# Reworking the handover from the MLP up-projection to the down-projection: buffer placement, first-stage loads, spills and drains

A Trainium2 kernel in raw Bass, reviewed for correctness before it was run.

## The reference

~~~python
import math
import jax, jax.numpy as jnp
from jax import lax
import numpy as np
D_MODEL = 2048
BATCH = 1
SEQ = 512
DEPTH = 1
RNN_WIDTH = D_MODEL // 2
RNN_BLOCKS = 16
RNN_BLOCK_DIM = RNN_WIDTH // RNN_BLOCKS
CONV_WIDTH = 4
LRU_C = 8.0
N_HEADS = 8
HEAD_DIM = 128
ATTN_WIDTH = N_HEADS * HEAD_DIM
IDX_HEADS = 16
IDX_DIM = 64
INDEX_TOPK_MAX = 256
Q_BLOCK = 64
D_FF = 4 * D_MODEL
NORM_EPS = 1e-6
SPLITS = (RNN_WIDTH, RNN_WIDTH, ATTN_WIDTH, ATTN_WIDTH, ATTN_WIDTH,
          IDX_HEADS * IDX_DIM, IDX_DIM, IDX_HEADS, D_MODEL, D_MODEL)
D_IN = sum(SPLITS)
SPLIT_OFFSETS = tuple(int(o) for o in np.cumsum(SPLITS)[:-1])
kernel_name = 'hybrid_rglru_dsa_gated_block'
def rms_norm(x, g):
    xf = x.astype(jnp.float32)
    y = xf * lax.rsqrt(jnp.mean(xf * xf, axis=-1, keepdims=True) + NORM_EPS)
    return (y * g.astype(jnp.float32)).astype(x.dtype)
def causal_depthwise_conv(x, w, b):
    S = x.shape[1]
    xp = jnp.pad(x, ((0, 0), (CONV_WIDTH - 1, 0), (0, 0)))
    y = b
    for j in range(CONV_WIDTH):
        y = y + w[j] * xp[:, j:j + S]
    return y
def block_diag_linear(x, w, b):
    B, S, C = x.shape
    xb = x.reshape(B, S, RNN_BLOCKS, RNN_BLOCK_DIM)
    y = jnp.einsum('bsnd,nde->bsne', xb, w).reshape(B, S, C)
    return y + b
def rg_lru(x, w_r, b_r, w_i, b_i, lam):
    xf = x.astype(jnp.float32)
    r = jax.nn.sigmoid(block_diag_linear(xf, w_r.astype(jnp.float32), b_r.astype(jnp.float32)))
    i = jax.nn.sigmoid(block_diag_linear(xf, w_i.astype(jnp.float32), b_i.astype(jnp.float32)))
    log_a = -LRU_C * r * jax.nn.softplus(-lam.astype(jnp.float32))
    a = jnp.exp(log_a)
    mult = jnp.sqrt(-jnp.expm1(2.0 * log_a))
    u = mult * i * xf
    def combine(left, right):
        a1, b1 = left
        a2, b2 = right
        return a1 * a2, a2 * b1 + b2
    _, h = lax.associative_scan(combine, (a, u), axis=1)
    return h.astype(x.dtype)
def dsa_sparse_attention(q, k, v, iq, ik, iw, slopes):
    B, S = q.shape[0], q.shape[1]
    n_keys = S
    topk = min(INDEX_TOPK_MAX, n_keys // 4)
    n_blocks = S // Q_BLOCK
    key_pos = jnp.arange(S, dtype=jnp.int32)
    idx_scale = IDX_DIM ** -0.5
    w_scale = IDX_HEADS ** -0.5
    attn_scale = HEAD_DIM ** -0.5
    def one_block(blk):
        start = blk * Q_BLOCK
        qb = lax.dynamic_slice_in_dim(q, start, Q_BLOCK, axis=1)
        iqb = lax.dynamic_slice_in_dim(iq, start, Q_BLOCK, axis=1)
        iwb = lax.dynamic_slice_in_dim(iw, start, Q_BLOCK, axis=1)
        q_pos = start + jnp.arange(Q_BLOCK, dtype=jnp.int32)
        logits = jnp.einsum('bqhd,bsd->bqhs', iqb, ik).astype(jnp.float32) * idx_scale
        index_score = jnp.einsum('bqhs,bqh->bqs', jax.nn.relu(logits),
                                 iwb.astype(jnp.float32) * w_scale)
        causal = key_pos[None, :] <= q_pos[:, None]
        index_score = jnp.where(causal[None], index_score, -jnp.inf)
        _, sel = lax.top_k(index_score, topk)
        k_sel = jax.vmap(lambda kk, ii: kk[ii])(k, sel)
        v_sel = jax.vmap(lambda vv, ii: vv[ii])(v, sel)
        s = jnp.einsum('bqhd,bqkhd->bhqk', qb, k_sel).astype(jnp.float32) * attn_scale
        dist = (q_pos[None, :, None] - sel).astype(jnp.float32)
        s = s - slopes[None, :, None, None] * dist[:, None]
        valid = sel <= q_pos[None, :, None]
        s = jnp.where(valid[:, None], s, -jnp.inf)
        p = jax.nn.softmax(s, axis=-1).astype(v.dtype)
        o = jnp.einsum('bhqk,bqkhd->bqhd', p, v_sel)
        return o.reshape(B, Q_BLOCK, N_HEADS * HEAD_DIM)
    out = lax.map(one_block, jnp.arange(n_blocks, dtype=jnp.int32))
    return out.transpose(1, 0, 2, 3).reshape(B, S, N_HEADS * HEAD_DIM)
def setup_inputs(seed: int = 0) -> dict:
    key = jax.random.key(seed)
    ks = jax.random.split(key, 20)
    f32 = jnp.float32
    def nrm(k, shape, fan_in):
        return jax.random.normal(k, shape, f32) * (fan_in ** -0.5)
    x = jax.random.normal(ks[0], (BATCH, SEQ, D_MODEL), f32)
    norm_mix_g = 1.0 + 0.02 * jax.random.normal(ks[1], (DEPTH, D_MODEL), f32)
    w_in = nrm(ks[2], (DEPTH, D_MODEL, D_IN), D_MODEL)
    conv_w = nrm(ks[3], (DEPTH, CONV_WIDTH, RNN_WIDTH), CONV_WIDTH)
    conv_b = 0.02 * jax.random.normal(ks[4], (DEPTH, RNN_WIDTH), f32)
    w_rg_r = nrm(ks[5], (DEPTH, RNN_BLOCKS, RNN_BLOCK_DIM, RNN_BLOCK_DIM), RNN_BLOCK_DIM)
    b_rg_r = 0.02 * jax.random.normal(ks[6], (DEPTH, RNN_WIDTH), f32)
    w_rg_i = nrm(ks[7], (DEPTH, RNN_BLOCKS, RNN_BLOCK_DIM, RNN_BLOCK_DIM), RNN_BLOCK_DIM)
    b_rg_i = 0.02 * jax.random.normal(ks[8], (DEPTH, RNN_WIDTH), f32)
    u = jax.random.uniform(ks[9], (DEPTH, RNN_WIDTH), f32, 0.9, 0.999)
    a0 = u ** (1.0 / LRU_C)
    lru_lambda = jnp.log(a0) - jnp.log1p(-a0)
    w_branch_rnn = nrm(ks[10], (DEPTH, RNN_WIDTH, D_MODEL), RNN_WIDTH)
    w_branch_attn = nrm(ks[11], (DEPTH, ATTN_WIDTH, D_MODEL), ATTN_WIDTH)
    w_out = nrm(ks[12], (DEPTH, D_MODEL, D_MODEL), D_MODEL)
    norm_mlp_g = 1.0 + 0.02 * jax.random.normal(ks[13], (DEPTH, D_MODEL), f32)
    w_mlp_up = nrm(ks[14], (DEPTH, D_MODEL, D_FF), D_MODEL)
    w_mlp_down = nrm(ks[15], (DEPTH, D_FF, D_MODEL), D_FF)
    norm_final_g = 1.0 + 0.02 * jax.random.normal(ks[16], (D_MODEL,), f32)
    return {'x': x, 'norm_mix_g': norm_mix_g, 'w_in': w_in, 'conv_w': conv_w,
            'conv_b': conv_b, 'w_rg_r': w_rg_r, 'b_rg_r': b_rg_r, 'w_rg_i': w_rg_i,
            'b_rg_i': b_rg_i, 'lru_lambda': lru_lambda, 'w_branch_rnn': w_branch_rnn,
            'w_branch_attn': w_branch_attn, 'w_out': w_out, 'norm_mlp_g': norm_mlp_g,
            'w_mlp_up': w_mlp_up, 'w_mlp_down': w_mlp_down, 'norm_final_g': norm_final_g}
def reference(x, norm_mix_g, w_in, conv_w, conv_b, w_rg_r, b_rg_r, w_rg_i, b_rg_i,
              lru_lambda, w_branch_rnn, w_branch_attn, w_out, norm_mlp_g,
              w_mlp_up, w_mlp_down, norm_final_g):
    B, S, _ = x.shape
    slopes = 2.0 ** (-8.0 * jnp.arange(1, N_HEADS + 1, dtype=jnp.float32) / N_HEADS)
    h = x
    for l in range(DEPTH):
        u = rms_norm(h, norm_mix_g[l])
        proj = u @ w_in[l]
        (rx, rgate, q, k, v, iq, ik, iw, gate_a, gate_b) = jnp.split(proj, SPLIT_OFFSETS, axis=-1)
        xc = causal_depthwise_conv(rx, conv_w[l], conv_b[l])
        ya = rg_lru(xc, w_rg_r[l], b_rg_r[l], w_rg_i[l], b_rg_i[l], lru_lambda[l]) * jax.nn.gelu(rgate)
        yb = dsa_sparse_attention(q.reshape(B, S, N_HEADS, HEAD_DIM),
                                  k.reshape(B, S, N_HEADS, HEAD_DIM),
                                  v.reshape(B, S, N_HEADS, HEAD_DIM),
                                  iq.reshape(B, S, IDX_HEADS, IDX_DIM), ik, iw, slopes)
        mixed = (jax.nn.sigmoid(gate_a) * (ya @ w_branch_rnn[l])
                 + jax.nn.sigmoid(gate_b) * (yb @ w_branch_attn[l]))
        h = h + mixed @ w_out[l]
        u = rms_norm(h, norm_mlp_g[l])
        h = h + jnp.square(jax.nn.relu(u @ w_mlp_up[l])) @ w_mlp_down[l]
    return rms_norm(h, norm_final_g)
_drawn_inputs = setup_inputs
def setup_inputs(seed=0):
    import zlib
    import numpy as np
    out = dict(_drawn_inputs(seed))
    spreads = {}
    factors = {'b_rg_r': 48.384, 'b_rg_i': 36.994, 'norm_mlp_g': 3.154, 'norm_final_g': 8.465}
    for name, (base, spread) in spreads.items():
        noise = np.random.default_rng([zlib.crc32(name.encode()), seed]).standard_normal(out[name].shape)
        drawn = base * np.exp(spread * noise) if base else spread * noise
        out[name] = __import__('jax').numpy.asarray(drawn.astype(out[name].dtype))
    for name, factor in factors.items():
        out[name] = (out[name] * factor).astype(out[name].dtype)
    return out
~~~

## The kernel before

This version passed the check below.

Parts that the change does not touch are left out, as marked.

~~~python
import numpy as np
import concourse.bass as bass
from concourse import mybir
F32 = mybir.dt.float32
F32R = mybir.dt.float32r
ACT = mybir.ActivationFunctionType
ALU = mybir.AluOpType
AX = mybir.AxisListType
P = 128
S = 512
D = 2048
RNN = D // 2
HEADS = 8
HD = 128
IDX_HEADS = 16
IDX_DIM = 64
D_FF = 4 * D
TOPK = min(256, S // 4)
LRU_C = 8.0
EPS = 1e-6
TT = S // P
KD = D // P
KR = RNN // P
PAD = 4
RXW = S + PAD
C_RX, C_RG, C_Q, C_K, C_V = 0, RNN, 2 * RNN, 3 * RNN, 4 * RNN
C_IQ = 5 * RNN
C_IK = C_IQ + IDX_HEADS * IDX_DIM
C_GA = C_IK + IDX_DIM + IDX_HEADS
C_GB = C_GA + D
IKW = IDX_DIM + IDX_HEADS
U_IQRX = 1
U_RG = U_IQRX + 16
U_GA = U_RG + 8
U_WR = U_GA + 16
U_HD = U_WR + 8
U_GB = U_HD + 24
U_WO = U_GB + 24
U_ML = U_WO + 16
PAIRS = D_FF // 256
KP = KD // 2
GROUPS = PAIRS // 4
B_IQRX = 1
B_RG = B_IQRX + 16
B_GA = B_RG + 8
B_WR = B_GA + 16
B_HD = B_WR + 16
B_GB = B_HD + 24
B_WO = B_GB + 32
B_ML = B_WO + 16
PRODUCTS = ["A11 B11", "S1 T1", "S2 T2", "A12 B21", "S3 T3", "S4 B22", "A22 T4"]
AT = "ACABACA"
A11, S1, S2, A12, S3, S4, A22 = range(7)
NEG = -3.0e38
HALVES = [slice(0, IDX_DIM), slice(IDX_DIM, 2 * IDX_DIM)]
CHUNK_W = [P * (t + 1) for t in range(TT)]
CHUNK_O = [sum(CHUNK_W[:t]) for t in range(TT)]
PACKED = sum(CHUNK_W)
PR_GMLP, PR_CW, PR_CB, PR_BR, PR_BI, PR_LAM, PR_GMIX = 0, 16, 48, 56, 64, 72, 80
PR_ROWS = 96
LRU_DVE = ["conv0", "conv1", "conv2", "conv3", "asq", "var", "gated", "u", "scan", "y", "lo"]
LRU_ACT = ["r", "i", "a", "th", "mult", "hi"]
# ... lines 63 to 66 left out
class Semaphores:
    def __init__(self, nc):
        self.x_in = [nc.alloc_semaphore(f"x_in{t}") for t in range(TT)]
        self.diag_ok = nc.alloc_semaphore("diag_ok")
        self.rsb_t = nc.alloc_semaphore("rsb_t")
        self.rsb_ok = nc.alloc_semaphore("rsb_ok")
        self.rg_mul = nc.alloc_semaphore("rg_mul")
        self.ga_mul = nc.alloc_semaphore("ga_mul")
        self.ga_sig = nc.alloc_semaphore("ga_sig")
        self.gb_sig = nc.alloc_semaphore("gb_sig")
        self.kq_lo = nc.alloc_semaphore("kq_lo")
        self.ik_hi = nc.alloc_semaphore("ik_hi")
        self.ik_lo = nc.alloc_semaphore("ik_lo")
        self.iq_hi = nc.alloc_semaphore("iq_hi")
        self.kq_hi = nc.alloc_semaphore("kq_hi")
        self.fin_g = nc.alloc_semaphore("fin_g")
        self.fin_sum = nc.alloc_semaphore("fin_sum")
        self.par_in = nc.alloc_semaphore("par_in")
        self.g_in = nc.alloc_semaphore("g_in")
        self.ikd_in = nc.alloc_semaphore("ikd_in")
        self.bd_in = nc.alloc_semaphore("bd_in")
        self.h_in = nc.alloc_semaphore("h_in")
        self.out_st = nc.alloc_semaphore("out_st")
        self.ident_ok = nc.alloc_semaphore("ident_ok")
        self.zeros_ok = nc.alloc_semaphore("zeros_ok")
        self.mask_ok = nc.alloc_semaphore("mask_ok")
        self.par_t = nc.alloc_semaphore("par_t")
        self.par_ok = nc.alloc_semaphore("par_ok")
        self.lam_step = nc.alloc_semaphore("lam_step")
        self.x_ready = nc.alloc_semaphore("x_ready")
        self.ss_ready = nc.alloc_semaphore("ss_ready")
        self.rs_ready = nc.alloc_semaphore("rs_ready")
        self.feat_t = nc.alloc_semaphore("feat_t")
        self.feat_hi = nc.alloc_semaphore("feat_hi")
        self.feat_lo = nc.alloc_semaphore("feat_lo")
        self.hi_ready = nc.alloc_semaphore("hi_ready")
        self.lo_ready = nc.alloc_semaphore("lo_ready")
        self.quarter = nc.alloc_semaphore("quarter")
        self.drained = nc.alloc_semaphore("drained")
        self.iwt = nc.alloc_semaphore("iwt")
        self.iw_ok = nc.alloc_semaphore("iw_ok")
        self.idx_mm = nc.alloc_semaphore("idx_mm")
        self.relu_done = nc.alloc_semaphore("relu_done")
        self.acc_done = nc.alloc_semaphore("acc_done")
        self.topk_step = nc.alloc_semaphore("topk_step")
        self.sel_ok = nc.alloc_semaphore("sel_ok")
        self.lru_hi = nc.alloc_semaphore("lru_hi")
        self.lru_lo = nc.alloc_semaphore("lru_lo")
        self.lru_mm = nc.alloc_semaphore("lru_mm")
        self.lru_v = nc.alloc_semaphore("lru_v")
        self.lru_a = nc.alloc_semaphore("lru_a")
        self.scores_ready = nc.alloc_semaphore("scores_ready")
        self.biased = nc.alloc_semaphore("biased")
        self.negmax = nc.alloc_semaphore("negmax")
        self.exped = nc.alloc_semaphore("exped")
        self.recip = nc.alloc_semaphore("recip")
        self.normed = nc.alloc_semaphore("normed")
        self.p_t = nc.alloc_semaphore("p_t")
        self.pt_done = nc.alloc_semaphore("pt_done")
        self.v_t = nc.alloc_semaphore("v_t")
        self.vt_ok = nc.alloc_semaphore("vt_ok")
        self.av_ready = nc.alloc_semaphore("av_ready")
        self.yb_done = nc.alloc_semaphore("yb_done")
        self.yb_hi = nc.alloc_semaphore("yb_hi")
        self.yb_lo = nc.alloc_semaphore("yb_lo")
        self.mix_ok = nc.alloc_semaphore("mix_ok")
        self.mix_hi = nc.alloc_semaphore("mix_hi")
        self.mix_lo = nc.alloc_semaphore("mix_lo")
        self.h_sp = nc.alloc_semaphore("h_sp")
        self.hh_zero = nc.alloc_semaphore("hh_zero")
        self.h_acc = [nc.alloc_semaphore(f"h_acc{n}") for n in range(2)]
        self.ss2_ok = nc.alloc_semaphore("ss2_ok")
        self.rs2_ok = nc.alloc_semaphore("rs2_ok")
        self.st_t = nc.alloc_semaphore("st_t")
        self.st_raw = nc.alloc_semaphore("st_raw")
        self.st_add = nc.alloc_semaphore("st_add")
        self.st_hi = nc.alloc_semaphore("st_hi")
        self.st_lo = nc.alloc_semaphore("st_lo")
        self.up_a = [nc.alloc_semaphore(f"up_a{k}") for k in range(2)]
        self.up_b = [nc.alloc_semaphore(f"up_b{k}") for k in range(2)]
        self.up_add = nc.alloc_semaphore("up_add")
        self.up_hi = nc.alloc_semaphore("up_hi")
        self.up_lo = nc.alloc_semaphore("up_lo")
        self.up_mm = nc.alloc_semaphore("up_mm")
        self.up_snap = nc.alloc_semaphore("up_snap")
        self.up_part = nc.alloc_semaphore("up_part")
        self.up_c = nc.alloc_semaphore("up_c")
        self.up_relu = nc.alloc_semaphore("up_relu")
        self.up_sq = nc.alloc_semaphore("up_sq")
        self.hs_add = nc.alloc_semaphore("hs_add")
        self.hs_hi = nc.alloc_semaphore("hs_hi")
        self.hs_lo = nc.alloc_semaphore("hs_lo")
        self.hs_sph = [nc.alloc_semaphore(f"hs_sph{k}") for k in range(2)]
        self.hs_spl = [nc.alloc_semaphore(f"hs_spl{k}") for k in range(2)]
        self.dn_s = [nc.alloc_semaphore(f"dn_s{q}") for q in range(7)]
        self.dn_b11 = [nc.alloc_semaphore(f"dn_b11{k}") for k in range(2)]
        self.dn_b12 = [nc.alloc_semaphore(f"dn_b12{k}") for k in range(2)]
        self.dn_b21 = nc.alloc_semaphore("dn_b21")
        self.dn_b22 = nc.alloc_semaphore("dn_b22")
        self.dn_add = nc.alloc_semaphore("dn_add")
        self.dn_hi = nc.alloc_semaphore("dn_hi")
        self.dn_lo = nc.alloc_semaphore("dn_lo")
        self.dn_mm = nc.alloc_semaphore("dn_mm")
        self.dn_v = nc.alloc_semaphore("dn_v")
        self.dn_a = nc.alloc_semaphore("dn_a")
        self.dn_p = nc.alloc_semaphore("dn_p")
        self.fin_row = nc.alloc_semaphore("fin_row")
        self.fin_ss = nc.alloc_semaphore("fin_ss")
        self.fin_rs = nc.alloc_semaphore("fin_rs")
        self.fin_ok = nc.alloc_semaphore("fin_ok")
        self.fin_half = nc.alloc_semaphore("fin_half")
        self.raw_in = [nc.alloc_semaphore(f"raw_in{k}") for k in range(2)]
def hybrid_block(nc, x, g_mix, w_in, conv_w, conv_b, w_r, b_r, w_i, b_i, lam, w_br, w_ba, w_out,
                 g_mlp, w_up, w_down, g_fin, out):
    KB = 1024
    BASE = (nc.sbuf_base + 63) // 64 * 64
# ... lines 183 to 230 left out
    HALF = S // 2
# ... lines 232 to 238 left out
    def both_parts(k, j):
        return sums_near[k][:, j].rearrange("p c n -> p (c n)") if k in sums_near else ssum[k][:, :, j]
    up_a = [at("up_a0", 0, [P, 8, 256], F32), at("up_a1", 144, [P, 8, 256], F32)]
    up_b = [at("up_b0", 8, [P, 8, 256], F32), at("up_b1", 152, [P, 8, 256], F32)]
    up_e = at("up_e", 140, [P, 8, P], F32)
    ring = [24, 16, 160, 168, 176, 128, 32]
    uwhi = [at(f"uwhi{k}", ring[k], [P, 8, P], F32R) for k in range(4)]
    uwlo = [at(f"uwlo{k}", ring[k] + 4, [P, 8, P], F32R) for k in range(4)]
    up_out = at("up_out", 95, [P, 3, 2048], F32)
    c21 = at("c21", 79, [P, HALF], F32)
    snap = {n: at(f"snap_{n}", kb, [P, HALF], F32) for n, kb in (("P1", 71), ("U2", 94), ("U3", 47))}
    state_q = at("state_Q", 62, [P, 2, HALF], F32)
    h21 = at("h21", 46, [P, HALF], F32)
    hraw = hs[0]
    hhi = at("hhi", 197, [P, 7, HALF], F32R)
    hlo = at("hlo", 190, [P, 7, HALF], F32R)
    dhi = [at(f"dhi{k}", ring[k], [P, 2, S], F32R) for k in range(7)]
    dlo = [at(f"dlo{k}", ring[k] + 4, [P, 2, S], F32R) for k in range(7)]
    d11 = [at("d11_0", 0, [P, 4, S], F32), at("d11_1", 184, [P, 4, S], F32)]
    d12 = [at("d12_0", 8, [P, 4, S], F32), at("d12_1", 192, [P, 4, S], F32)]
    d21, d22 = at("d21", 72, [P, 4, S], F32), at("d22", 112, [P, 4, S], F32)
    dn_e = [at("dn_e0", 140, [P, 2, S], F32), at("dn_e1", 136, [P, 2, S], F32)]
    dn_at = [144, 152, 120, 64, 56, 48, 40]
    dsum = [at(f"dsum{q}", dn_at[q], [P, 2, 4, HALF], F32R) for q in range(7)]
    dshi, dslo = ([v[:, c] for v in dsum] for c in range(2))
    hh = at("hh", 80, [P, TT, D], F32)
    dn_tmp = [at(f"dn_tmp{r}", 200 + 2 * r, [P, S], F32) for r in range(2)]
    gfin = at("gfin", 184, [P, D], F32)
    finjunk = at("finjunk", 192, [P, 1024], F32)
    top = 204.0
    ident = at("ident", top, [P, P], F32)
    par = at("par", top + 0.5, [P, PR_ROWS], F32)
    par_rows = at("par_rows", R4 + 54.5, [PR_ROWS, P], F32)
    bd = at("bd", R4 + 52.5, [P, 2, 2, P], F32)
    iwq = at("iwq", top + 0.875, [P, TT - 1, IDX_HEADS], F32)
    small = at("small", top + 1.0625, [P, 128], F32)
    sp_t = at("sp_t", top + 1.5625, [P, 8, 8], F32)
# ... lines 276 to 287 left out
    stream = [nc.alloc_psum_tensor(f"stream{b}", [P, S], F32) for b in range(4)]
    aux = [nc.alloc_psum_tensor(f"aux{b}", [P, S], F32) for b in range(4)]
# ... lines 290 to 299 left out
    sums_d = nc.dram_tensor("sums_d", [GROUPS, 7, P, 2, 4, HALF], F32, kind="Internal").ap()
    h_d = nc.dram_tensor("h_d", [S, D], F32, kind="Internal").ap().rearrange("(t p) d -> p t d", p=P)
# ... lines 302 to 327 left out
    def dn_parts(g, n, hf):
# ... lines 329 to 331 left out
        return b11, b12, b21, b22, [b11, e, b11, b21, b12, b22, e]
    def dn_bank(n, j, r):
        return bank[4 * n + r] if AT[j] == "A" else bank[(2 if AT[j] == "B" else 3) + 4 * r]
    def dn_cols(n, half):
# ... lines 336 to 339 left out
    def _(sp):
# ... lines 341 to 374 left out
        def up_load(i, u, first):
# ... lines 376 to 385 left out
            sp.dma_start(up_b[k][:], w_up_k[:, 1, :, bass.ds(256 * i, 256)]).then_inc(s.up_b[k], 16)
        def spill(g, u):
            sp.wait_ge(s.hs_lo, 4 * g + u + 1)
            for c, v, sem in ((1, hlo, s.hs_spl), (0, hhi, s.hs_sph)):
                sp.dma_start(sums_d[bass.ds(g, 1), :, :, c, u].rearrange("a q p n -> p (a q) n"),
                             v[:].bitcast(F32)).then_inc(sem[u % 2], 16)
        def spilled(k, n):
            sp.wait_ge(s.hs_spl[k], 16 * n)
            sp.wait_ge(s.hs_sph[k], 16 * n)
        for u in range(4):
            if u == 3:
# ... lines 397 to 406 left out
        def load12(g, n):
            dn_load(d12[dn_buf(g, n)], s.dn_b12[dn_buf(g, n)], (g, n), 0, 1)
        def load21(g, n):
            dn_load(d21, s.dn_b21, (g, n), 1, 0)
        def load22(g, n):
            dn_load(d22, s.dn_b22, (g, n), 1, 1)
        def load_sums(g, q):
            sp.dma_start(dsum[q][:].bitcast(F32).rearrange("p c i n -> p (c i n)"),
                         sums_d[bass.ds(g, 1), q].rearrange("a p c i n -> (a p) (c i n)")).then_inc(s.dn_s[q], 16)
        sp.wait_ge(s.up_lo, 7 * 30 + 7)
        spill(GROUPS - 1, 1)
        load11(0, 0)
        load12(0, 0)
        sp.wait_ge(s.up_lo, 7 * 31 + 7)
        for k in range(2):
            spilled(k, 2)
        load_sums(0, 0)
        load_sums(0, 1)
        spill(GROUPS - 1, 2)
        sp.wait_ge(s.up_mm, 4 + 7 * PAIRS)
        load22(0, 0)
        sp.wait_ge(s.up_sq, 1 + 2 * PAIRS)
        load21(0, 0)
        load_sums(0, 2)
        sp.wait_ge(s.up_sq, 2 + 2 * PAIRS)
        load_sums(0, 3)
        load_sums(0, 4)
        sp.wait_ge(s.hs_add, 4 * PAIRS)
        load_sums(0, 5)
        load_sums(0, 6)
        def dn_loads(g, n, more, first=False):
            st = 2 * g + n
            if first:
                sp.wait_ge(s.dn_lo, 9)
                load11(0, 1)
                sp.wait_ge(s.dn_lo, 10)
                load12(0, 1)
                spill(GROUPS - 1, 3)
                sp.wait_ge(s.dn_lo, 12)
                load22(0, 1)
                load21(0, 1)
                for k in range(2):
                    spilled(k, PAIRS // 2)
                load11(1, 0)
                load12(1, 0)
                return
            sp.wait_ge(s.dn_lo, 14 * st + 9)
            load21(g + n, 1 - n)
            if more:
                load11(g + 1, n)
            sp.wait_ge(s.dn_lo, 14 * st + 10)
            if more:
                load12(g + 1, n)
            sp.wait_ge(s.dn_lo, 14 * st + 12)
            load22(g + n, 1 - n)
        def next_sums(g, q):
            sp.wait_ge(s.dn_mm, 7 + 28 * g + 14 + 2 * q + 2)
            load_sums(g + 1, q)
        def dn_group(g, more, first=False):
# ... lines 466 to 481 left out
    def _(pool):
# ... lines 483 to 514 left out
        for c in range(KR):
            pool.wait_ge(s.rsb_ok, 1)
            pool.wait_ge(s.drained, B_RG + c + 1)
            pool.tensor_tensor(rg[:, c], rg[:, c], rs_b[:], ALU.mult).then_inc(s.rg_mul, 1)
        def gate_mults(i):
            for c in range(4 * i, 4 * i + 4):
                pool.wait_ge(s.drained, B_GA + c + 1)
                pool.tensor_tensor(mix[:, c], mix[:, c], rs_b[:], ALU.mult).then_inc(s.ga_mul, 1)
        for i in range(1, 4):
# ... lines 524 to 529 left out
        for i in range(5):
            if i:
                pool.wait_ge(s.drained, B_WO + 4 * i)
            if i < 4:
                pool.dma_start(h[:, :, 512 * i:512 * i + 512], x_t[:, :, 512 * i:512 * i + 512]).then_inc(s.h_in, 16)
# ... lines 535 to 537 left out
        def hid_sums(i):
            pool.wait_ge(s.up_sq, 2 * i + 4)
            pool.tensor_tensor(hraw[:, S1], h21[:], hraw[:, A22], ALU.subtract).then_inc(s.hs_add, 1)
            pool.tensor_tensor(hraw[:, S3], hraw[:, A11], h21[:], ALU.subtract).then_inc(s.hs_add, 1)
            pool.wait_ge(s.hs_add, 4 * i + 1)
            pool.tensor_tensor(hraw[:, S2], hraw[:, S1], hraw[:, A11], ALU.subtract).then_inc(s.hs_add, 1)
            pool.wait_ge(s.hs_add, 4 * i + 3)
            pool.tensor_tensor(hraw[:, S4], hraw[:, S2], hraw[:, A12], ALU.add).then_inc(s.hs_add, 1)
        with pool.Fori(0, PAIRS) as i:
            hid_sums(i)
        pool.wait_ge(s.up_mm, 4 + 7 * PAIRS)
        pool.memset(hh[:, 2:4, dn_cols(1, 0)], 0.0).then_inc(s.hh_zero, 1)
        def add_h(n):
            pool.wait_ge(s.dn_v, 6 * n + 6)
            pool.wait_ge(s.dn_p, 2 + 8 * n + 8)
            for t, half in ((0, 0), (0, 1), (2, 1), (2, 0)):
                pool.dma_start(hh[:, t:t + 2, dn_cols(n, half)], h_d[:, t:t + 2, dn_cols(n, half)],
                               accum_op=ALU.add).then_inc(s.h_acc[n], 16)
        def dn_adds(g, n, first, last):
            e = 16 * g + 8 * n
            if not first:
                pool.wait_ge(s.h_acc[n], 16 * 4)
            for k, (t, j) in enumerate(((2, 1), (0, 2), (2, 4), (0, 5))):
                if last and k >= 2:
                    continue
                if first and k < 2:
                    pool.wait_ge(s.dn_a, 8 + e + 2 * k + 2)
                    pool.sem_inc(s.dn_p, 2)
                    if n == 0 and k == 1:
                        pool.wait_ge(s.hs_spl[1], 16 * (PAIRS // 2))
                        pool.wait_ge(s.hs_sph[1], 16 * (PAIRS // 2))
                        pool.sem_inc(s.dn_p, 2)
                    continue
                for r in range(2):
                    pool.wait_ge(s.dn_a, 8 + e + 2 * k + r + 1)
                    v = hh[:, t + r, dn_cols(n, 1)]
                    pool.tensor_tensor(v, v, dn_tmp[r][:], ALU.add).then_inc(s.dn_p, 1)
        dn_adds(0, 0, True, False)
        add_h(0)
        dn_adds(0, 1, True, False)
        add_h(1)
        with pool.Fori(1, GROUPS - 1) as g:
            dn_adds(g, 0, False, False)
            dn_adds(g, 1, False, False)
        dn_adds(GROUPS - 1, 0, False, False)
        pool.wait_ge(s.dn_lo, 14 * 14 + 8)
        pool.wait_ge(s.dn_add, 8 * 15)
        pool.dma_start(gfin[:], g_fin.rearrange("(a d) -> a d", a=1).broadcast_to([P, D])).then_inc(s.g_in, 16)
        dn_adds(GROUPS - 1, 1, False, True)
# ... lines 587 to 592 left out
    def _(act):
# ... lines 594 to 627 left out
        def keys():
            act.wait_ge(s.rsb_t, 1)
            nc.scalar.copy(rs_b[:], aux[1][:]).then_inc(s.rsb_ok, 1)
            act.wait_ge(s.drained, 1)
            act.dma_start(ikd[IDX_DIM:2 * IDX_DIM, :], ikw[0:IDX_DIM, :]).then_inc(s.ikd_in, 16)
            nc.scalar.copy(ikhi[0:IDX_DIM, :], ikw[0:IDX_DIM, :]).then_inc(s.ik_hi, 1)
# ... lines 634 to 670 left out
        for i in range(2):
# ... lines 672 to 675 left out
            for q in range(4):
                act.wait_ge(s.quarter, 4 * (U_RG + 3) + q + 1 + 16 * i)
                nc.scalar.copy(rg[:, 4 * i + q], stream[q][:]).then_inc(s.drained, 1)
        gelu(1)
        act.wait_ge(s.lam_step, 23)
# ... lines 681 to 685 left out
        for i in range(4):
# ... lines 687 to 713 left out
            for q in range(4):
                act.wait_ge(s.quarter, 4 * (U_GA + 3) + q + 1 + 16 * i)
                nc.scalar.copy(mix[:, 4 * i + q], stream[q][:]).then_inc(s.drained, 1)
        for i in range(4):
            next_hi(U_WR, 2, i, 0)
# ... lines 719 to 766 left out
        def gate_b(i, first, last):
# ... lines 768 to 782 left out
            for q in range(4):
                act.wait_ge(s.drained, B_GB + q + 1 + 8 * i)
                nc.scalar.activation(gb[:, q], gb[:, q], ACT.Sigmoid).then_inc(s.gb_sig, 1)
            next_hi(U_GB, 6, i, 4)
# ... lines 787 to 809 left out
        def squares(c, tiles=(0, 1, 2, 3), done=0):
            act.wait_ge(s.drained, B_WO + 4 * c + 4)
            for e, t in enumerate(tiles):
                if c or t:
# ... lines 814 to 831 left out
        def up_act(g, u, first, hooks={}):
# ... lines 833 to 837 left out
            for j in range(7):
                act.wait_ge(s.up_mm, n + j + 1)
                if j == 1 and not first:
                    act.wait_ge(s.up_c, 3 * i)
                    nc.scalar.copy(snap["U3"][:], a_old).then_inc(s.up_snap, 1)
                if j == 3 and not first:
                    nc.scalar.activation(c21[:], a_old, ACT.Relu).then_inc(s.up_snap, 1)
                if j == 4:
                    act.wait_ge(s.up_c, 3 * i + 1)
                    nc.scalar.copy(snap["P1"][:], a).then_inc(s.up_snap, 1)
                if j == 5:
                    act.wait_ge(s.up_c, 3 * i + 3)
                    nc.scalar.copy(state_q[:], c).then_inc(s.up_snap, 1)
                if j == 6:
                    act.wait_ge(s.up_c, 3 * i + 2)
                    nc.scalar.copy(snap["U2"][:], a).then_inc(s.up_snap, 1)
                if j in hooks:
# ... lines 855 to 869 left out
        def hid_relu(g, u):
            i = 4 * g + u - 1
            begun = not isinstance(i, int) or i >= 1
            act.wait_ge(s.up_c, 3 * i + 6)
            nc.scalar.activation(up_out[:, :, 0:HALF], up_out[:, :, 0:HALF], ACT.Relu).then_inc(s.up_relu, 1)
            act.wait_ge(s.up_snap, 5 * i + 5)
            if begun:
                act.wait_ge(s.hs_add, 4 * i)
            nc.scalar.activation(h21[:], c21[:], ACT.Square).then_inc(s.up_sq, 1)
        def hid_square(g, u):
            i = 4 * g + u - 1
            begun = not isinstance(i, int) or i >= 1
            act.wait_ge(s.up_relu, i + 1)
            if begun:
                act.wait_ge(s.hs_spl[u % 2], 32 * g + 16 * ((u - 2) // 2 + 1))
            nc.scalar.activation(hraw[:, 0:7:3], up_out[:, :, 0:HALF], ACT.Square).then_inc(s.up_sq, 1)
        def hid_hi(g, u):
            i = 4 * g + u - 1
            act.wait_ge(s.hs_add, 4 * i + 4)
            if not isinstance(i, int) or i >= 1:
                act.wait_ge(s.hs_sph[u % 2], 32 * g + 16 * ((u - 2) // 2 + 1))
            nc.scalar.copy(hhi[:], hraw[:]).then_inc(s.hs_hi, 1)
        def hook0():
# ... lines 893 to 910 left out
        def dn_out(g, n, j, begins=False):
            st = 2 * g + n
            k = {1: 0, 2: 1, 4: 2, 5: 3}[j]
            t = 0 if j in (2, 5) else 2
            scale = nrs2 if j in (2, 4) else rs2
            for r in range(2):
                if begins:
                    nc.scalar.activation(hh[:, t + r, dn_cols(n, 1)], dn_bank(n, j, r)[:], ACT.Copy,
                                         scale=scale[:, t + r:t + r + 1]).then_inc(s.dn_a, 1)
                    continue
                act.wait_ge(s.dn_p, 8 * st + 2 * k + r + 1)
                nc.scalar.activation(dn_tmp[r][:], dn_bank(n, j, r)[:], ACT.Copy,
                                     scale=scale[:, t + r:t + r + 1]).then_inc(s.dn_a, 1)
        def dn_act(g, n, first, last, begins=False):
            st = 2 * g + n
            for m in range(14):
                j, hf = m // 2, m % 2
                if first and m < 7:
                    act.wait_ge(s.up_mm, min(4 + 7 * PAIRS, 4 + 7 * PAIRS - 3 + m))
                else:
                    act.wait_ge(s.dn_mm, 14 * st + m + 1)
                if first and m == 1:
                    act.wait_ge(s.up_c, 3 * PAIRS)
                    nc.scalar.copy(snap["U3"][:], up_bank(3, 0)[:, 0:HALF]).then_inc(s.up_snap, 1)
                if first and m == 3:
                    nc.scalar.activation(c21[:], up_bank(3, 0)[:, 0:HALF], ACT.Relu).then_inc(s.up_snap, 1)
                if m == 2 and not first:
                    dn_out(g - 1 + n, 1 - n, 4)
# ... lines 939 to 947 left out
                elif j == 3:
                    act.wait_ge(s.dn_b21, 16 * st + 16)
                elif j == 5:
                    act.wait_ge(s.dn_b22, 16 * st + 16)
                else:
                    act.wait_ge(s.dn_add, 8 * st + {1: 0, 2: 2, 4: 4, 6: 6}[j] + hf + 1)
                nc.scalar.copy(dhi[m % 7][:], parts[j]).then_inc(s.dn_hi, 1)
                if first and m == 3:
                    hid_relu(GROUPS, 0)
                if first and m == 5:
                    hid_square(GROUPS, 0)
                if first and m == 7:
                    hid_hi(GROUPS, 0)
                if last and m == 11:
                    for t in range(TT):
                        act.wait_ge(s.dn_v, 6 * 15 + 2)
                        act.wait_ge(s.dn_p, 2 + 8 * 15)
                        if t:
                            act.wait_ge(s.fin_ss, t)
                        nc.scalar.activation(finjunk[:], hh[:, t, 0:1024], ACT.Square,
                                             accum_out=sq3[:, t, 0:1]).then_inc(s.fin_ss, 1)
# ... lines 969 to 1007 left out
    def _(dve):
        V = nc.vector
# ... lines 1010 to 1057 left out
        def keys():
            dve.wait_ge(s.rsb_ok, 1)
            dve.wait_ge(s.quarter, 4)
            V.tensor_tensor(ikw[0:IKW, :], aux[3][0:IKW, :], rs_b[0:IKW, :], ALU.mult).then_inc(s.drained, 1)
        def keys_lo():
            for k, src in enumerate((ikw, ikd)):
# ... lines 1064 to 1080 left out
        for i in range(2):
            for j in range(8):
# ... lines 1083 to 1087 left out
                if j == 3:
                    for q in range(4):
                        for e in range(2):
                            dve.wait_ge(s.iq_hi, 8 * i + 2 * q + e + 1)
                            ins = V.tensor_tensor(iq[HALVES[1 - e], q, e, P:S], stream[q][HALVES[e], P:S],
                                                  iq[HALVES[e], q, e, P:S].bitcast(F32), ALU.subtract)
                        ins.then_inc(s.drained, 1)
                for q in range(4):
                    if j == 7:
                        dve.wait_ge(s.quarter, 4 * (U_IQRX + 7) + q + 1 + 32 * i)
                        V.tensor_tensor(rx[:, 4 * i + q, PAD:RXW], stream[q][:], rs_b[:], ALU.mult).then_inc(s.drained, 1)
                    if j >= 4 and q < 3:
                        acc_step(i, 3 * (j - 4) + q)
# ... lines 1101 to 1282 left out
        def out_sums(i):
            dve.wait_ge(s.h_in, 16 * i + 16)
            for t in range(TT):
                v = h[:, t, 512 * i:512 * i + 512]
                dve.wait_ge(s.quarter, 4 * (U_WO + 3) + t + 1 + 16 * i)
                V.tensor_tensor(v, stream[t][:], v, ALU.add).then_inc(s.drained, 1)
        for i in range(4):
            for j in range(4):
# ... lines 1291 to 1337 left out
        def hid_out(i, u, j):
            dve.wait_ge(s.up_mm, 7 * i + 8 + j)
            dve.wait_ge(s.up_snap, 5 * i + {0: 1, 2: 4}[j])
            if j == 0:
                dve.wait_ge(s.up_sq, 2 * i + 2)
                if isinstance(i, int) and i == 0:
                    dve.wait_ge(s.ss2_ok, 16)
            parts = [(up_bank(u, 3), 0, snap["P1"], ALU.add)] if j == 0 else \
                [(up_bank(u, 5), 1, snap["U2"], ALU.subtract), (None, 2, snap["U3"], ALU.subtract)]
            for b, x, part, op in parts:
                left = b[:, 0:HALF] if b else state_q[:, 0]
                V.tensor_tensor(up_out[:, x, 0:HALF], left, part[:], op).then_inc(s.up_part, 1)
            for b, x, part, op in parts:
                right, v = b[:, HALF:S] if b else state_q[:, 1], up_out[:, x, 0:HALF]
                dve.wait_ge(s.up_part, 3 * i + x + 1)
                V.tensor_tensor(v, v, right, ALU.add).then_inc(s.up_c, 1)
        def hid_lo(i):
            dve.wait_ge(s.hs_hi, i + 1)
# ... lines 1356 to 1375 left out
        with dve.Fori(1, GROUPS) as g:
            for u in range(4):
                up_dve(g, u, False)
        def dn_sum(g, n, j, t, begins=False, rows=(0, 1)):
            scale = nrs2 if j in (2, 4) else rs2
            for r in rows:
                v = hh[:, t + r, dn_cols(n, 0 if j in (0, 3, 6) else 1)]
                if begins:
                    V.tensor_scalar(v, dn_bank(n, j, r)[:], scale[:, t + r:t + r + 1], None, ALU.mult).then_inc(s.dn_v, 1)
                    continue
                V.scalar_tensor_tensor(out=v, in0=dn_bank(n, j, r)[:], scalar=scale[:, t + r:t + r + 1], in1=v,
                                       op0=ALU.mult, op1=ALU.add).then_inc(s.dn_v, 1)
        def dn_dve(g, n, first, begins=False):
            st = 2 * g + n
            for m in range(14):
                j, hf = m // 2, m % 2
                b11, b12, b21, b22, parts = dn_parts(g, n, hf)
                def add(k, dst, x, y):
                    if k:
                        dve.wait_ge(s.dn_add, 8 * st + 2 * k + hf - 1)
                    V.tensor_tensor(dst, x, y, ALU.add).then_inc(s.dn_add, 1)
                if first and m in (0, 2):
                    hid_out(PAIRS - 1, 3, m)
                if m == 0 and not first:
                    dve.wait_ge(s.dn_mm, 14 * st + m + 1)
                    dn_sum(g - 1 + n, 1 - n, 3, 0)
                if m == 6 and not first:
                    dve.wait_ge(s.dn_mm, 14 * st + m + 1)
                    if begins:
                        dve.wait_ge(s.hh_zero, 1)
                    dn_sum(g - 1 + n, 1 - n, 6, 2, begins)
                if m == 8 and not first:
                    dve.wait_ge(s.dn_mm, 14 * st + m + 1)
                    if not begins:
                        dve.wait_ge(s.h_acc[n], 16 * 4)
                    dn_sum(g, n, 0, 0, begins)
                if j == 0:
# ... lines 1413 to 1416 left out
                    elif m == 0:
                        dve.wait_ge(s.up_lo, 7 * PAIRS)
                    if not first or m == 0:
                        add(0, dn_e[hf][:], b11, b12)
                if j == 1 and not first:
                    dve.wait_ge(s.dn_b22, 16 * st + 16)
                    dve.wait_ge(s.dn_lo, 14 * st + 1 + hf)
                    add(1, b11, dn_e[hf][:], b22)
                if first and m == 4:
                    dve.wait_ge(s.dn_mm, 7 + 2)
                    dn_sum(0, 0, 0, 0, True)
                    dve.wait_ge(s.dn_b22, 16)
                    for k in range(2):
                        dve.wait_ge(s.dn_lo, 1 + k)
                        dve.wait_ge(s.dn_add, 1 + k)
                        V.tensor_tensor(d11[0][:, 2 * k:2 * k + 2], dn_e[k][:], d22[:, 2 * k:2 * k + 2],
                                        ALU.add).then_inc(s.dn_add, 1)
                if j == 2:
                    add(2, b12, b12, b22)
                if j == 3:
                    dve.wait_ge(s.dn_b21, 16 * st + 16)
                    dve.wait_ge(s.dn_lo, 14 * st + 3 + hf)
                    add(3, dn_e[hf][:], b11, b21)
                dve.wait_ge(s.dn_hi, 14 * st + m + 1)
                V.tensor_tensor(dlo[m % 7][:], parts[j], dhi[m % 7][:].bitcast(F32), ALU.subtract).then_inc(s.dn_lo, 1)
                if first and m == 1:
                    dve.wait_ge(s.up_mm, 4 + 7 * PAIRS)
                    add(0, dn_e[hf][:], b11, b12)
                if first and m == 0:
                    hid_lo(PAIRS - 2)
                if first and m == 7:
                    hid_lo(PAIRS - 1)
        dn_dve(0, 0, True, True)
        dn_dve(0, 1, False, True)
        with dve.Fori(1, GROUPS - 1) as g:
            dn_dve(g, 0, False)
            dn_dve(g, 1, False)
        dn_dve(GROUPS - 1, 0, False)
        dn_dve(GROUPS - 1, 1, False)
        def row_sum(t):
# ... lines 1457 to 1467 left out
        for j, t in ((3, 0), (4, 2)):
            dve.wait_ge(s.dn_mm, end + 2 * j + 2)
            if j == 4:
                dve.wait_ge(s.dn_p, 2 + 8 * 15 + 4)
            dn_sum(GROUPS - 1, 1, j, t)
        dve.wait_ge(s.fin_row, 1)
        dn_sum(GROUPS - 1, 1, 5, 0, rows=(0,))
        dve.wait_ge(s.dn_mm, end + 12)
        dn_sum(GROUPS - 1, 1, 5, 0, rows=(1,))
        row_sum(0)
# ... lines 1478 to 1482 left out
        dn_sum(GROUPS - 1, 1, 6, 2, rows=(0,))
        dve.wait_ge(s.dn_mm, end + 14)
        dn_sum(GROUPS - 1, 1, 6, 2, rows=(1,))
        row_sum(2)
# ... lines 1487 to 1493 left out
    def _(pe):
        T = nc.tensor
        PE_ONLY = [pe.engine]
# ... lines 1497 to 1507 left out
        def feature_unit(n, slot, hi_t, lo_t, k0, first, last, free, t0=0):
            pe.wait_ge(s.lo_ready, n + 1)
            wh, wl = four(whi[slot]), four(wlo[slot])
            for m in range(4):
                if first and free is not None:
                    pe.wait_ge(s.drained, free[m])
                c = slice(P * m, P * m + P)
                products(stream[m][:, t0:S], [(wh[:, k, c], wl[:, k, c], hi_t[k0 + k][:, t0:S], lo_t[k0 + k][:, t0:S])
                                              for k in range(4)], first, last).then_inc(s.quarter, 1)
                yield m
        def token_unit(n, slot, hi_t, lo_t, k0, first, last, free):
            pe.wait_ge(s.lo_ready, n + 1)
            wh, wl = four(whi[slot]), four(wlo[slot])
            for t in range(TT):
                if first:
                    pe.wait_ge(s.drained, free + t + 1)
                c = slice(P * t, P * t + P)
                products(stream[t][:], [(hi_t[k0 + k][:, c], lo_t[k0 + k][:, c], wh[:, k], wl[:, k])
# ... lines 1526 to 1533 left out
        def turn_h(k):
            pe.wait_ge(s.drained, B_WO + 4 * (k // 2) + 4)
            if k >= 2:
                pe.wait_ge(s.st_raw, 3 * k - 3)
# ... lines 1538 to 1577 left out
        def turn_iw():
            pe.wait_ge(s.drained, 1)
            for t in range(1, TT):
                ins = T.transpose(aux[0][:, IKW * (t - 1):IKW * t], ikw[0:IKW, P * t:P * t + P], ident[0:IKW, 0:IKW])
# ... lines 1582 to 1808 left out
INPUTS = ["x", "norm_mix_g", "w_in", "conv_w", "conv_b", "w_rg_r", "b_rg_r", "w_rg_i", "b_rg_i", "lru_lambda",
          "w_branch_rnn", "w_branch_attn", "w_out", "norm_mlp_g", "w_mlp_up", "w_mlp_down", "norm_final_g"]
def kernel(**inputs):
# ... lines 1812 to 1815 left out
    for name in INPUTS:
        a = np.ascontiguousarray(inputs[name])
        arrays[f"in_{name}"] = a
        args.append(nc.dram_tensor(f"in_{name}", a.shape, F32, kind="ExternalInput").ap())
    args.append(nc.dram_tensor("out", (1, S, D), F32, kind="ExternalOutput").ap())
# ... lines 1821 to 1823 left out
~~~

## The change

The change shortens the stall between the last up-projection pair and the first down-projection stage. It swaps `d22` with the second hidden-sum slot, moves `c21`, and lets the first weight and sum loads start as soon as each scratch region is dead, gated on `up_c` and a smaller `hs_add` count. The last pair's squaring, splitting and spill move later in stage 0. The first drain gets its own buffers, `dn_tmp_first`, so that it need not wait for that spill.

~~~diff
--- before.py
+++ after.py
@@ -244,9 +244,9 @@
     ring = [24, 16, 160, 168, 176, 128, 32]
     uwhi = [at(f"uwhi{k}", ring[k], [P, 8, P], F32R) for k in range(4)]
     uwlo = [at(f"uwlo{k}", ring[k] + 4, [P, 8, P], F32R) for k in range(4)]
     up_out = at("up_out", 95, [P, 3, 2048], F32)
-    c21 = at("c21", 79, [P, HALF], F32)
+    c21 = at("c21", 39, [P, HALF], F32)
     snap = {n: at(f"snap_{n}", kb, [P, HALF], F32) for n, kb in (("P1", 71), ("U2", 94), ("U3", 47))}
     state_q = at("state_Q", 62, [P, 2, HALF], F32)
     h21 = at("h21", 46, [P, HALF], F32)
     hraw = hs[0]
@@ -255,15 +255,16 @@
     dhi = [at(f"dhi{k}", ring[k], [P, 2, S], F32R) for k in range(7)]
     dlo = [at(f"dlo{k}", ring[k] + 4, [P, 2, S], F32R) for k in range(7)]
     d11 = [at("d11_0", 0, [P, 4, S], F32), at("d11_1", 184, [P, 4, S], F32)]
     d12 = [at("d12_0", 8, [P, 4, S], F32), at("d12_1", 192, [P, 4, S], F32)]
-    d21, d22 = at("d21", 72, [P, 4, S], F32), at("d22", 112, [P, 4, S], F32)
+    d21, d22 = at("d21", 72, [P, 4, S], F32), at("d22", 152, [P, 4, S], F32)
     dn_e = [at("dn_e0", 140, [P, 2, S], F32), at("dn_e1", 136, [P, 2, S], F32)]
-    dn_at = [144, 152, 120, 64, 56, 48, 40]
+    dn_at = [144, 112, 120, 64, 56, 48, 40]
     dsum = [at(f"dsum{q}", dn_at[q], [P, 2, 4, HALF], F32R) for q in range(7)]
     dshi, dslo = ([v[:, c] for v in dsum] for c in range(2))
     hh = at("hh", 80, [P, TT, D], F32)
     dn_tmp = [at(f"dn_tmp{r}", 200 + 2 * r, [P, S], F32) for r in range(2)]
+    dn_tmp_first = [at(f"dn_tmp_first{r}", 184 + 2 * r, [P, S], F32) for r in range(2)]
     gfin = at("gfin", 184, [P, D], F32)
     finjunk = at("finjunk", 192, [P, 1024], F32)
     top = 204.0
     ident = at("ident", top, [P, P], F32)
@@ -420,34 +421,35 @@
         sp.wait_ge(s.up_lo, 7 * 31 + 7)
         for k in range(2):
             spilled(k, 2)
         load_sums(0, 0)
+        load22(0, 0)
+        sp.wait_ge(s.up_mm, 4 + 7 * PAIRS)
         load_sums(0, 1)
+        load_sums(0, 2)
+        load21(0, 0)
+        sp.wait_ge(s.up_c, 3 * PAIRS + 1)
+        load_sums(0, 3)
         spill(GROUPS - 1, 2)
-        sp.wait_ge(s.up_mm, 4 + 7 * PAIRS)
-        load22(0, 0)
-        sp.wait_ge(s.up_sq, 1 + 2 * PAIRS)
-        load21(0, 0)
-        load_sums(0, 2)
-        sp.wait_ge(s.up_sq, 2 + 2 * PAIRS)
-        load_sums(0, 3)
+        sp.wait_ge(s.up_c, 3 * PAIRS + 3)
         load_sums(0, 4)
-        sp.wait_ge(s.hs_add, 4 * PAIRS)
         load_sums(0, 5)
+        sp.wait_ge(s.hs_add, 4 * PAIRS - 2)
         load_sums(0, 6)
         def dn_loads(g, n, more, first=False):
             st = 2 * g + n
             if first:
                 sp.wait_ge(s.dn_lo, 9)
                 load11(0, 1)
                 sp.wait_ge(s.dn_lo, 10)
                 load12(0, 1)
-                spill(GROUPS - 1, 3)
                 sp.wait_ge(s.dn_lo, 12)
                 load22(0, 1)
                 load21(0, 1)
+                spill(GROUPS - 1, 3)
                 for k in range(2):
                     spilled(k, PAIRS // 2)
+                sp.wait_ge(s.dn_p, 10)
                 load11(1, 0)
                 load12(1, 0)
                 return
             sp.wait_ge(s.dn_lo, 14 * st + 9)
@@ -561,18 +563,20 @@
                 if last and k >= 2:
                     continue
                 if first and k < 2:
                     pool.wait_ge(s.dn_a, 8 + e + 2 * k + 2)
+                    if n == 1 and k == 1:
+                        pool.wait_ge(s.hs_spl[1], 16 * (PAIRS // 2))
+                        pool.wait_ge(s.hs_sph[1], 16 * (PAIRS // 2))
                     pool.sem_inc(s.dn_p, 2)
                     if n == 0 and k == 1:
-                        pool.wait_ge(s.hs_spl[1], 16 * (PAIRS // 2))
-                        pool.wait_ge(s.hs_sph[1], 16 * (PAIRS // 2))
                         pool.sem_inc(s.dn_p, 2)
                     continue
                 for r in range(2):
                     pool.wait_ge(s.dn_a, 8 + e + 2 * k + r + 1)
                     v = hh[:, t + r, dn_cols(n, 1)]
-                    pool.tensor_tensor(v, v, dn_tmp[r][:], ALU.add).then_inc(s.dn_p, 1)
+                    drained = dn_tmp_first if first and n == 0 else dn_tmp
+                    pool.tensor_tensor(v, v, drained[r][:], ALU.add).then_inc(s.dn_p, 1)
         dn_adds(0, 0, True, False)
         add_h(0)
         dn_adds(0, 1, True, False)
         add_h(1)
@@ -918,9 +922,10 @@
                     nc.scalar.activation(hh[:, t + r, dn_cols(n, 1)], dn_bank(n, j, r)[:], ACT.Copy,
                                          scale=scale[:, t + r:t + r + 1]).then_inc(s.dn_a, 1)
                     continue
                 act.wait_ge(s.dn_p, 8 * st + 2 * k + r + 1)
-                nc.scalar.activation(dn_tmp[r][:], dn_bank(n, j, r)[:], ACT.Copy,
+                drained = dn_tmp_first if isinstance(g, int) and st == 0 else dn_tmp
+                nc.scalar.activation(drained[r][:], dn_bank(n, j, r)[:], ACT.Copy,
                                      scale=scale[:, t + r:t + r + 1]).then_inc(s.dn_a, 1)
         def dn_act(g, n, first, last, begins=False):
             st = 2 * g + n
             for m in range(14):
@@ -953,11 +958,11 @@
                     act.wait_ge(s.dn_add, 8 * st + {1: 0, 2: 2, 4: 4, 6: 6}[j] + hf + 1)
                 nc.scalar.copy(dhi[m % 7][:], parts[j]).then_inc(s.dn_hi, 1)
                 if first and m == 3:
                     hid_relu(GROUPS, 0)
-                if first and m == 5:
+                if first and m == 8:
                     hid_square(GROUPS, 0)
-                if first and m == 7:
+                if first and m == 10:
                     hid_hi(GROUPS, 0)
                 if last and m == 11:
                     for t in range(TT):
                         act.wait_ge(s.dn_v, 6 * 15 + 2)
@@ -1422,18 +1427,24 @@
                     dve.wait_ge(s.dn_b22, 16 * st + 16)
                     dve.wait_ge(s.dn_lo, 14 * st + 1 + hf)
                     add(1, b11, dn_e[hf][:], b22)
                 if first and m == 4:
-                    dve.wait_ge(s.dn_mm, 7 + 2)
-                    dn_sum(0, 0, 0, 0, True)
                     dve.wait_ge(s.dn_b22, 16)
                     for k in range(2):
                         dve.wait_ge(s.dn_lo, 1 + k)
                         dve.wait_ge(s.dn_add, 1 + k)
                         V.tensor_tensor(d11[0][:, 2 * k:2 * k + 2], dn_e[k][:], d22[:, 2 * k:2 * k + 2],
                                         ALU.add).then_inc(s.dn_add, 1)
-                if j == 2:
+                        if k == 0:
+                            dve.wait_ge(s.dn_mm, 7 + 2)
+                            dn_sum(0, 0, 0, 0, True)
+                if j == 2 and not first:
                     add(2, b12, b12, b22)
+                if first and m == 6:
+                    for k in range(2):
+                        dve.wait_ge(s.dn_add, 4 + k)
+                        V.tensor_tensor(d12[0][:, 2 * k:2 * k + 2], d12[0][:, 2 * k:2 * k + 2],
+                                        d22[:, 2 * k:2 * k + 2], ALU.add).then_inc(s.dn_add, 1)
                 if j == 3:
                     dve.wait_ge(s.dn_b21, 16 * st + 16)
                     dve.wait_ge(s.dn_lo, 14 * st + 3 + hf)
                     add(3, dn_e[hf][:], b11, b21)
@@ -1443,9 +1454,9 @@
                     dve.wait_ge(s.up_mm, 4 + 7 * PAIRS)
                     add(0, dn_e[hf][:], b11, b12)
                 if first and m == 0:
                     hid_lo(PAIRS - 2)
-                if first and m == 7:
+                if first and m == 10:
                     hid_lo(PAIRS - 1)
         dn_dve(0, 0, True, True)
         dn_dve(0, 1, False, True)
         with dve.Fori(1, GROUPS - 1) as g:
~~~

## The check

The check is the build for the chip, then a run in the instruction-level simulator with its race detector on. The run must end, and the outputs must be finite and agree with the reference within bounds. The ways it can end:

A. it passes
B. a data race: two accesses to the same memory (SBUF, PSUM or DRAM) that nothing orders, a PSUM bank conflict among them
C. a semaphore race: a wait that different increments can meet, or an increment or clear that is not ordered with a wait and can change what the wait sees
D. deadlock or hang: instructions wait on each other for ever, whether the build finds the cycle, the simulator stops, or the run times out
E. NaN or inf turns up in an output or on the way
F. wrong values: finite, but they differ from the reference by more than the check allows
G. a read of memory that was never written or still holds another tile's data, or an access out of bounds
H. the build refuses the kernel: no space, an operand or instruction that the hardware rules do not allow, or a check of the builder such as low-precision accumulation
I. the chip stops the program with an error

## The review, before the run

Offsets below are KB per partition.

**Early loads, first group.**
- `d22` now sits at 152-160, the old `up_b[1]`. It is loaded after `up_lo` reaches 7*31+7, when no up weight is read any more. Safe.
- `dsum[1]` (112-120) and `dsum[2]` (120-128) load after `up_mm` reaches 4+7*PAIRS, when the up sums are dead. Safe.
- `dsum[3]` (64-72) covers snap P1 at 71. Pair i's `up_c` values are 3i+4 to 3i+6, so 3*PAIRS+1 is the last pair's x=0 sum, after P1 was read. Safe.
- `dsum[4]` (56-64) covers `state_q` at 62, and `dsum[6]` covers U3 at 47. Both are read before `up_c` reaches 3*PAIRS+3. Safe.
- `dsum[6]` also covers `h21` at 46. Its readers are S1 and S3, `hs_add` 4*PAIRS-3 and 4*PAIRS-2, and the wait is 4*PAIRS-2. Safe.

**`dn_add` in stage 0.** m=0 and m=1 give 1 and 2, m=4 gives 3 and 4, m=6 gives 5 and 6, and `add(3)` gives 7 and 8. ACT's waits of 3+hf for j=2 and 5+hf for j=4 still name the right sums. `d22` is last used at m=11, before `load22(0, 1)` after `dn_lo` 12.

**`dn_tmp_first` (184-188).** ACT selects it for st 0 and Pool for n 0, so they agree. Pool's `dn_p` runs 2, 4, 6, then two adds to 8 and two to 10. SP waits for 10 before `load11(1, 0)` writes the overlapping 184-192. For n=1, ACT needs 13 and 14. Pool grants these only after both last spills, so `dn_tmp` at 200-204 does not hit `hhi`. Safe.

**Deadlock.**
- `hid_square` at m=8 needs spill u=2, which SP issues before any wait on the last pair's squares.
- `hid_hi` at m=10 needs Pool's sums.
- `hid_lo` follows in DVE at m=10, then the u=3 spill.
- `dn_p` 10 needs stage 1 up to its early drains, whose four weight blocks are already requested.

No cycle found.

**`c21` at 39-40: the place that deserves the least trust.** In the down phase it overlaps `dlo[6]` (36-40). That is ordered: `hid_relu` at m=3 reads `c21` before ACT's `dhi[6]` copy releases DVE at m=6.

The up loop is the problem. Resident there are:
- `up_a`/`up_b`, 32 KB
- `uwhi`/`uwlo`, 32 KB
- `up_e`, 4 KB
- `hhi`/`hlo`, 14 KB

Out of 204 KB that leaves 122: 32-140 and 176-190.

The state sums need 8 k × 7 products × hi and lo × 1 KB = 112 KB. Scratch takes 10: `up_out` 3, `snap` 3, `state_q` 2, `h21` 1, `c21` 1. `hraw` must share `hlo`; `hid_square` waiting on the lo spill before writing `hraw` fits that. 112+10 fills 122 exactly.

The old scratch addresses (46, 47, 62-63, 71, 79, 94, 95, 103, 111) leave exactly 14 KB for sums at 32-46. Byte 39 is inside it, and nothing in the diff moves the sums. The sum declarations are left out, so this rests on arithmetic.

ACT writes `c21` at step j=3 of every pair but the first, and PE reads the sums on every pair. What shows first depends on the layout:
- - [stub] The previous pair's product 3 has finished, because `up_mm` covers it. The next product 3 waits on a weight split that ACT appears to make after `c21`. The overwrite is then ordered and silent. A12's lo part becomes relu values of order one or more, and C11 = P1 + A12·B21 is wrong from the second pair on. The values stay finite, because `c21` does not depend on A12.
- In (c, j, n) order, 39-40 would be A11's lo part. Product 0 reads it with no order against ACT's write, and the race detector would report that first.

A compact 14 KB block fits `sums_near` better.

Numerics elsewhere are unchanged: the same additions on the same operands.

Chances: A 0.20, B 0.25, C 0.02, D 0.04, E 0.01, F 0.45, G 0.01, H 0.01, I 0.01.

Forecast: F

## The result

The version read memory that it had not written, or went out of bounds.

~~~text
RuntimeError: Attempt to read data for sbuf tensor sums7_107 (id: 64) accessed memory that's potentially conflicting with
  - c21_123 (line 184, 
~~~

## The repair

A later version passed the same check. Against the failing version:

~~~diff
--- before.py
+++ after.py
@@ -239,20 +239,20 @@
     def both_parts(k, j):
         return sums_near[k][:, j].rearrange("p c n -> p (c n)") if k in sums_near else ssum[k][:, :, j]
     up_a = [at("up_a0", 0, [P, 8, 256], F32), at("up_a1", 144, [P, 8, 256], F32)]
     up_b = [at("up_b0", 8, [P, 8, 256], F32), at("up_b1", 152, [P, 8, 256], F32)]
     up_e = at("up_e", 140, [P, 8, P], F32)
     ring = [24, 16, 160, 168, 176, 128, 32]
     uwhi = [at(f"uwhi{k}", ring[k], [P, 8, P], F32R) for k in range(4)]
     uwlo = [at(f"uwlo{k}", ring[k] + 4, [P, 8, P], F32R) for k in range(4)]
     up_out = at("up_out", 95, [P, 3, 2048], F32)
-    c21 = at("c21", 39, [P, HALF], F32)
-    snap = {n: at(f"snap_{n}", kb, [P, HALF], F32) for n, kb in (("P1", 71), ("U2", 94), ("U3", 47))}
+    c21 = at("c21", 47, [P, HALF], F32)
+    snap = {n: at(f"snap_{n}", kb, [P, HALF], F32) for n, kb in (("P1", 71), ("U2", 94), ("U3", 79))}
     state_q = at("state_Q", 62, [P, 2, HALF], F32)
     h21 = at("h21", 46, [P, HALF], F32)
     hraw = hs[0]
     hhi = at("hhi", 197, [P, 7, HALF], F32R)
     hlo = at("hlo", 190, [P, 7, HALF], F32R)
     dhi = [at(f"dhi{k}", ring[k], [P, 2, S], F32R) for k in range(7)]
     dlo = [at(f"dlo{k}", ring[k] + 4, [P, 2, S], F32R) for k in range(7)]
     d11 = [at("d11_0", 0, [P, 4, S], F32), at("d11_1", 184, [P, 4, S], F32)]
     d12 = [at("d12_0", 8, [P, 4, S], F32), at("d12_1", 192, [P, 4, S], F32)]
@@ -420,23 +420,22 @@
         load12(0, 0)
         sp.wait_ge(s.up_lo, 7 * 31 + 7)
         for k in range(2):
             spilled(k, 2)
         load_sums(0, 0)
         load22(0, 0)
         sp.wait_ge(s.up_mm, 4 + 7 * PAIRS)
         load_sums(0, 1)
         load_sums(0, 2)
+        sp.wait_ge(s.up_c, 3 * PAIRS + 3)
         load21(0, 0)
-        sp.wait_ge(s.up_c, 3 * PAIRS + 1)
         load_sums(0, 3)
         spill(GROUPS - 1, 2)
-        sp.wait_ge(s.up_c, 3 * PAIRS + 3)
         load_sums(0, 4)
         load_sums(0, 5)
         sp.wait_ge(s.hs_add, 4 * PAIRS - 2)
         load_sums(0, 6)
         def dn_loads(g, n, more, first=False):
             st = 2 * g + n
             if first:
                 sp.wait_ge(s.dn_lo, 9)
                 load11(0, 1)
~~~

## Which parts matter

Each of these was run through the same check:

- only the part of the repair at lines 248 to 249 (from `c21 = at("c21", 39, [P, HALF], F32)`) of the failing version: failed with a data race ("RaceCondition: Single-core race (core 0) / WRITE(d21_149) without proper synchronization with prior op READ(snap_U3_126) which is DVE instruction #1309, but this WRITE is only synchronized with DVE instructions through #1300. The current op is SDMA packets on HWDGE queue of SP (qSPDynamicHW) engines 0,1,2,3,4,5,6,7,8,9,10,11,12,13,14,15 (#247 on engine 0). / Prior Instruction I-5366 : DVE TensorTensor out=[dt.float32@up_out_122_set+4096:[[6144, 128], [1, 256]]] in=[dt.float32@state_Q_127_set:[[512, 128], [1, 256]], dt.float32@snap_U3_126_set:[[256, 128],")
- only the part of the repair at lines 429 to 433 (from `load21(0, 0)`) of the failing version: read memory that it had not written, or went out of bounds, as before

## Why

The fault is one line: `c21 = at("c21", 39, [P, HALF], F32)`. `HALF` is 256, so `c21` takes 1 KB per partition, bytes 39 to 40 KB. The tool says that a read of `sums7_107` touched memory conflicting with `c21_123`. So the new place overlaps a tensor that is still read while `c21` is in use.

The size fits a block of state sums. Seven products, a high and a low part, and 1 KB each make 14 KB for one k. The scratch tensors at 46 and above leave 32 to 46 KB free for such a block, and 39 is inside it. That placement is inferred, because the declarations are left out. The message confirms the overlap, not the exact bounds.

The order of events follows from the code shown. ACT writes `c21` in `up_act` with `if j == 3 and not first:` and `nc.scalar.activation(c21[:], a_old, ACT.Relu)`, for every pair but the first. The sums serve every pair of the up loop. Once `c21` is written, the shared bytes belong to it, and the next read of them through `sums7` is refused. The old place, 79, was clear of the sums, since the version before passed.

**The repair.** It exchanges two places that the passing version already used: `c21` goes to 47, where U3 was, and U3 goes to 79, where `c21` was. No scratch tensor then lies in the sums. This cures the fault, because the overlap itself is gone.

The exchange creates a new need. `d21` covers 72 to 80 KB, so it now overlaps U3. In the failing version the last wait shown before `load21(0, 0)` is for `up_mm` at 4+7*PAIRS, and DVE reads U3 after that. The run with only the address lines shows the result: WRITE(d21_149) against READ(snap_U3_126) by a DVE TensorTensor. Its output offset of 4096 elements is `up_out[:, 2]`, the x=2 sum of `hid_out`.

The repair therefore puts `sp.wait_ge(s.up_c, 3 * PAIRS + 3)` before `load21(0, 0)`. For the last pair, i = 31, the x=2 sum raises `up_c` to 3*31+6 = 99, which is 3*PAIRS+3. That sum first waits for the `up_part` increment of the instruction that read U3. So the wait covers the read.

`c21` at 47 lies under `dsum[6]` (40 to 48). `load_sums(0, 6)` waits for `hs_add` at 4*PAIRS-2. By then Pool has read `h21`, which ACT squared from `c21`, so `c21` is dead.

**The parts.** The wait change alone failed as before, so it does not touch this fault. The address change alone removed the refused read but raced. Both are needed together. The removed wait for 3*PAIRS+1 is implied by the wait for 3*PAIRS+3, which now comes before `load_sums(0, 3)`. The rest of the change (`d22`, `dn_tmp_first`, the later squares and spills) stays in the version that passed.

The evidence does not settle which engine made the refused read, on which trip, or which product's part was hit, since the message is cut off.

## On a chip

Yes. By the tool's message, the two tensors share SBUF bytes, so ACT's relu result would replace part of the sums, and later products would use it with nothing to stop the program. This rests on the code and on the overlap the tool reports. How far the output would move was not run.

## The review in hindsight

The review found the faulty line. It named `c21` at 39-40 as the least trusted place, worked out that 32 to 46 KB must hold a block of sums, and saw that ACT writes there while the sums are still needed. The tool's pairing of `sums7` with `c21` agrees.

It then chose F and gave G 0.01. The step that went wrong is "The overwrite is then ordered and silent." It assumed that the checker would let an ordered overwrite pass and that only the values would show it. But `c21` and the sums are separate named tensors, and case G covers a read of memory that still holds another tile's data. A write through `c21` followed by a read through the sums is that case, whatever orders the two. The read is refused before any output is compared, so F could not come first. That needed no knowledge of the order of the sums inside their block.

The alternative it weighed, a race in the (c, j, n) layout, was not what the tool reported.

The review's checks of the early loads agree with the code shown, for the addresses of the failing version. The race in the run of a part arose only after U3 was moved under `d21`.

## What to carry to other kernels

When a buffer is placed by hand at a new address, list every tensor that covers those bytes for the buffer's whole life, not only in the phase that the change aims to speed up. As a rule, this check's simulator refuses the first read of overwritten bytes through the tensor that lost them, even where semaphores order the accesses; expect that report before a wrong value, and do not expect a chip to give it. After exchanging two addresses, check again each load that lands on either place: here the exchange alone turned the refused read into a race, and the load needed a wait that covers the new occupant's last reader.
